# A change to a kernel

A Trainium2 kernel in Tile. Each change is traced through the code before it is run; then its result is given, and at the end why.

## The inputs

From the reference program:

~~~python
D_MODEL = 1024
BATCH = 1
SEQ = 1024
DEPTH = 1
DEC_BATCH = 8
DEC_SEQ = 16
PAST_LEN = 256
CHUNK = 64
Q_BLOCK = 2 * CHUNK
HEAD_DIM = 64
H_R = 8
H_F = 8
W_R = H_R * HEAD_DIM
W_F = H_F * HEAD_DIM
DECAY_LORA = 64
AAA_LORA = 64
GATE_LORA = 128
R_COLS = 3 * W_R + DECAY_LORA + AAA_LORA + GATE_LORA
F_COLS = 3 * W_F + H_F
G_COLS = 2 * D_MODEL
P_TOT = R_COLS + F_COLS + G_COLS
SPLIT_R = [W_R, 2 * W_R, 3 * W_R, 3 * W_R + DECAY_LORA, 3 * W_R + DECAY_LORA + AAA_LORA]
D_FF = -(-8 * D_MODEL // (3 * 256)) * 256
EPS = 1e-6
GN_EPS = 64e-5
SCALE = HEAD_DIM ** -0.5
kernel_name = "rwkv7_fox_gated_streaming_step"
_drawn_inputs = setup_inputs
def setup_inputs(seed: int = 0) -> dict:
    key = jax.random.key(seed)
    ks = iter(jax.random.split(key, 40))
    nrm = lambda shape, scale: jax.random.normal(next(ks), shape, jnp.float32) * scale
    uni = lambda shape, lo, hi: jax.random.uniform(next(ks), shape, jnp.float32, lo, hi)
    return {
        'x_prompt': nrm((BATCH, SEQ, D_MODEL), 1.0),
        'x_sample': nrm((DEC_BATCH, DEC_SEQ, D_MODEL), 1.0),
        'cache_fox_k': nrm((DEPTH, DEC_BATCH, PAST_LEN, H_F, HEAD_DIM), 1.0),
        'cache_fox_v': nrm((DEPTH, DEC_BATCH, PAST_LEN, H_F, HEAD_DIM), 1.0),
        'cache_fox_logf': jax.nn.log_sigmoid(3.0 + nrm((DEPTH, DEC_BATCH, PAST_LEN, H_F), 1.0)),
        'state_rwkv': nrm((DEPTH, DEC_BATCH, H_R, HEAD_DIM, HEAD_DIM), 0.5),
        'state_shift': nrm((DEPTH, DEC_BATCH, 1, R_COLS), 1.0),
        'norm1_g': 1.0 + nrm((DEPTH, D_MODEL), 0.1),
        'w_in': nrm((DEPTH, D_MODEL, P_TOT), D_MODEL ** -0.5),
        'rwkv_mu': uni((DEPTH, R_COLS), 0.0, 1.0),
        'rwkv_w0': uni((DEPTH, W_R), -6.5, -1.5),
        'rwkv_w2': nrm((DEPTH, DECAY_LORA, W_R), 0.1),
        'rwkv_a0': nrm((DEPTH, W_R), 0.1),
        'rwkv_a2': nrm((DEPTH, AAA_LORA, W_R), 0.5 * AAA_LORA ** -0.5),
        'rwkv_g2': nrm((DEPTH, GATE_LORA, W_R), GATE_LORA ** -0.5),
        'rwkv_k_k': 0.85 + nrm((DEPTH, W_R), 0.05),
        'rwkv_k_a': 1.0 + nrm((DEPTH, W_R), 0.05),
        'rwkv_r_k': nrm((DEPTH, H_R, HEAD_DIM), 0.1),
        'rwkv_lnx_g': 1.0 + nrm((DEPTH, W_R), 0.1),
        'rwkv_lnx_b': nrm((DEPTH, W_R), 0.01),
        'fox_bf': 3.0 + nrm((DEPTH, H_F), 0.5),
        'p_a': nrm((DEPTH, W_R, D_MODEL), W_R ** -0.5),
        'p_b': nrm((DEPTH, W_F, D_MODEL), W_F ** -0.5),
        'w_out': nrm((DEPTH, D_MODEL, D_MODEL), D_MODEL ** -0.5),
        'norm2_g': 1.0 + nrm((DEPTH, D_MODEL), 0.1),
        'w_gate': nrm((DEPTH, D_MODEL, D_FF), D_MODEL ** -0.5),
        'w_up': nrm((DEPTH, D_MODEL, D_FF), D_MODEL ** -0.5),
        'w_down': nrm((DEPTH, D_FF, D_MODEL), D_FF ** -0.5),
        'final_g': 1.0 + nrm((D_MODEL,), 0.1),
    }
def setup_inputs(seed=0):
    import zlib
    import numpy as np
    out = dict(_drawn_inputs(seed))
    spreads = {}
    factors = {'cache_fox_logf': 2.822, 'rwkv_lnx_b': 8.0}
    for name, (base, spread) in spreads.items():
        noise = np.random.default_rng([zlib.crc32(name.encode()), seed]).standard_normal(out[name].shape)
        drawn = base * np.exp(spread * noise) if base else spread * noise
        out[name] = __import__('jax').numpy.asarray(drawn.astype(out[name].dtype))
    for name, factor in factors.items():
        out[name] = (out[name] * factor).astype(out[name].dtype)
    return out
~~~

## The kernel

This version passes the check below. Parts that the changes do not touch are left out, as marked.

~~~python
import math
from contextlib import ExitStack
import concourse.bass as bass
import concourse.tile as tile
from concourse import mybir
from concourse._compat import with_exitstack
F32 = mybir.dt.float32
F32R = mybir.dt.float32r
BF16 = mybir.dt.bfloat16
AF = mybir.ActivationFunctionType
ALU = mybir.AluOpType
AX = mybir.AxisListType
PSUM = bass.MemoryType.PSUM
DRAM = bass.MemoryType.DRAM
P = 128
DM = 1024
NK = DM // P
SEQ = 1024
NB = 8
DT = 16
PAST = 256
NT = SEQ + NB * DT
NTT = NT // P
G = 384
NG = NT // G
WR = 512
RC = 1792
FC0 = RC
GC0 = RC + 1544
# ... lines 30 to 34 left out
NEG = -1.0e30
C = 64
NCH = SEQ // C
NCA = NT // C
# ... lines 39 to 45 stand in the diff
    V, S, T, GP = nc.vector, nc.scalar, nc.tensor, nc.gpsimd
    mult, add, sub = ALU.mult, ALU.add, ALU.subtract
    def dma(out, in_):
        nc.sync.dma_start(out, in_)
    def dma2(out, in_):
        nc.scalar.dma_start(out, in_)
    def pool(name, bufs=1, space=None, side=None, stack=ctx):
        kw = {}
        if space is not None:
            kw["space"] = space
        if side is not None:
# ... lines 57 to 62 stand in the diff
    g_s = dram.tile([2 * DM, NT], F32, name="g_s")
    oa_s = dram.tile([WR, NT], F32, name="oa_s")
    ob_s = dram.tile([WR, NT], F32, name="ob_s")
    qa_s = dram.tile([8, 4, SEQ], F32, name="qa_s")
# ... lines 67 to 69 left out
    ident = const.tile([P, P], F32, name="ident")
    GP.memset(ident, 0.0)
    GP.affine_select(out=ident, in_=ident, compare_op=ALU.not_equal, fill=1.0, base=0,
                     pattern=[[-1, P]], channel_multiplier=1)
    epsb = const.tile([P, 1], F32, name="epsb")
    GP.memset(epsb, EPS)
    def row_gain(pl, src, name):
        t_ = pl.tile([P, DM], F32, name=name, bufs=1)
# ... lines 78 to 85 left out
        S.activation(junk, xt, AF.Square, accum_out=ss)
        rs = small.tile([P, 1], F32, tag="rs", name="rs")
        S.activation(rs, ss, AF.Sqrt, scale=1.0 / DM, bias=epsb)
# ... lines 89 to 91 left out
    def norm_T(xt, hn, gbt, i, hi, lo, psp, pstag):
        rr = rstd_of(xt, hn)
        V.scalar_tensor_tensor(hn, in0=xt, scalar=rr, in1=gbt, op0=mult, op1=mult)
        g, j = i // 3, (i % 3) * P
        for q in range(2):
            ps = psp.tile([P, 4, P], F32, tag=pstag, name="psn")
            for kk in range(4):
                k = 4 * q + kk
                T.transpose(ps[:, kk, :], hn[:, k * P:(k + 1) * P], ident)
# ... lines 101 to 114 stand in the diff
            T.matmul(ps, wh(k), xh(k), start=(first and k == 0), stop=False)
            T.matmul(ps, wh(k), xl(k), start=False, stop=False)
            T.matmul(ps, wl(k), xh(k), start=False, stop=(last and k == nk - 1))
    st1 = ExitStack()
    wp_raw = 2
    wp1 = pool("wp1", 2, side="left", stack=st1)
# ... lines 121 to 125 left out
    stg = pool("stg", 2, side="right", stack=sth)
# ... lines 127 to 135 left out
    rp = pool("rp", 1, side="left", stack=str_)
    psr = pool("psr", 2, PSUM, side="left", stack=str_)
    ones_b = rp.tile([P, P], F32, name="ones_b")
    ones_m = rp.tile([P, P], F32, name="ones_m")
    for t_, v_ in ((ones_b, 1.0), (ones_m, 1.0 / C)):
# ... lines 141 to 148 stand in the diff
    GP.memset(bdt, 1.0)
# ... lines 150 to 160 stand in the diff
                         pattern=[[16, 4]], channel_multiplier=-1)
    GP.affine_select(out=bdt, in_=bdt, compare_op=ALU.is_ge, fill=0.0, base=0,
# ... lines 163 to 175 stand in the diff
    GP.memset(rmask[:, 1, 256:384].rearrange("p (b t) -> p b t", t=DT)[:, :, 0:1], 0.0)
    kkb = rp.tile([P, 1], F32, name="kkb")
    GP.memset(kkb, 1e-12)
    gnb = rp.tile([P, 1], F32, name="gnb")
# ... lines 180 to 183 left out
    for nm in ("rwkv_mu", "rwkv_w0", "rwkv_a0", "rwkv_k_k", "rwkv_k_a", "rwkv_lnx_g", "rwkv_lnx_b", "rwkv_r_k"):
# ... lines 185 to 191 left out
    pps = psr.tile([P, 512], F32, tag="ms", name="pps")
    T.transpose(pps[:, :r0], prow[:r0, :], ident[:r0, :r0])
    V.tensor_copy(prm[:, :r0], pps[:, :r0])
    def pc(nm, i):
        return prm[:, pcol[nm] + i:pcol[nm] + i + 1]
    omu = rp.tile([P, 14], F32, name="omu")
    V.tensor_scalar(omu, prm[:, 0:14], -1.0, 1.0, op0=mult, op1=add)
    oka = rp.tile([P, 4], F32, name="oka")
# ... lines 200 to 206 stand in the diff
    T.transpose(shps[:, :14 * NB], sh_in, ident[:14 * NB, :14 * NB])
    V.tensor_copy(shT.rearrange("p c b -> p b c"), shps[:, :14 * NB].rearrange("p (b c) -> p b c", b=NB))
    pending = []
    def flush():
# ... lines 211 to 252 stand in the diff
    def ms():
        return psr.tile([P, 512], F32, tag="ms", name="ms")
    def tt_(tag="t", bufs=NSLOT):
        return rp.tile([P, W2], F32, tag=tag, name=tag, bufs=bufs)
    def inv_tile():
        return rp.tile([P, 32, 32], F32, tag="inv", name="inv", bufs=NINV)
# ... lines 259 to 296 stand in the diff
        def per_pair(fn):
            for y, p, gs in ys:
                ps = ms()
                fn(ps[:, :G], p, gs)
        hsl = slice(2 * hf * P, 2 * (hf + 1) * P)
        lw = rp.tile([P, 2 * P], F32, tag="lw", name="lw")
        dma(lw[0:64, :], d["rwkv_w2"][0, :, hsl])
# ... lines 304 to 310 stand in the diff
        rn = tt_()
        for y, p, gs in ys:
            ps = ms()
            T.matmul(ps[:, :G], ones_b, kk[:, gs], start=True, stop=True)
            S.activation(rn[:, gs], ps[:, :G], AF.Ln, bias=kkb)
# ... lines 316 to 321 stand in the diff
            ps = ms()
            T.matmul(ps[:, :G], lw[64:128, y * P:(y + 1) * P], LT[64:128, :], start=True, stop=True)
            S.activation(a[:, gs], ps[:, :G], AF.Sigmoid, bias=pc("rwkv_a0", p))
        for y, p, gs in ys:
# ... lines 326 to 329 left out
        for y, p, gs in ys:
# ... lines 331 to 337 left out
        V.tensor_tensor(sw, dd, sw, op=sub)
        e3 = tt_()
        S.activation(e3, dd, AF.Exp, scale=KAPPA)
        e1 = sw
        S.activation(e1, sw, AF.Exp, scale=-KAPPA)
        e2 = dd
        S.activation(e2, dd, AF.Exp, scale=-KAPPA)
        dmn = rp.tile([P, 2, NC6], F32, tag="dmn", name="dmn", bufs=2)
        S.activation(dmn[:, :, 0:ncp], cm[:, :, 0:ncp], AF.Exp, scale=-KAPPA)
        sc = rp.tile([P, 2, NC6], F32, tag="sc", name="sc", bufs=2)
        e24 = dd4
# ... lines 349 to 369 stand in the diff
        bv = tt_()
        for y, p, gs in ys:
# ... lines 372 to 390 stand in the diff
            qs = slice(32 * q, 32 * q + 32)
            t0 = 32 * (q % 2)
            S.copy(dg[qs, 0:NC12, :], gab[qs, :, t0:t0 + 32])
        L = inv_tile()
# ... lines 395 to 398 left out
        for s in range(31):
            n, m = 31 - s, s + 1
            tmp = rp.tile([P, 256], F32, tag="tmp", name="tmp", bufs=2)
            tv = tmp[:, :n * m].rearrange("p (t j) -> p t j", j=m)
# ... lines 403 to 408 stand in the diff
        x3 = ch3(xt)
        for q in range(4):
            qs = slice(32 * q, 32 * q + 32)
# ... lines 412 to 417 left out
        ps = ms()
# ... lines 419 to 425 left out
        ps = ms()
# ... lines 427 to 429 left out
                         x3[h0 + 32:h0 + 64, c, 32:64], start=True, stop=True)
        for h0 in (0, 64):
            S.copy(x3[h0:h0 + 32, :, 32:64], ps[h0:h0 + 32, :NC12 * 32].rearrange("p (c t) -> p c t", t=32))
# ... lines 433 to 442 stand in the diff
            if c % 3 == 0:
                yps = psr.tile([P, 2, 3, C], F32, tag="y", name="yps", bufs=1)
            return yps
        def yout(c):
            if c % 3 == 2:
                S.copy(y4[:, :, c - 2:c + 1, :], yps)
        def solve_u(cp, c):
            w_sb = rp.tile([P, 2, 64], F32, tag="w_sb", name="w_sb", bufs=2)
            V.tensor_copy(w_sb, cp[:, 0])
# ... lines 452 to 492 stand in the diff
                ps = ms()
                for b in range(NB):
                    for hs in HS:
                        T.matmul(ps[hs, b * 64:(b + 1) * 64], src[hs, y, b, :], ident[hs, hs], start=True, stop=True)
                S.copy(dst[:, y].rearrange("p b j -> p (b j)"), ps)
        if g == 2:
            sraw = inv_tile().rearrange("p a b -> p (a b)").rearrange("p (y b j) -> p y b j", y=2, b=NB)
            for y, p, gs in ys:
                dma(sraw[:, y], d["state_rwkv"][0, :, 2 * p:2 * p + 2].rearrange("b h i j -> (h i) b j"))
            S0 = inv_tile().rearrange("p a b -> p (a b)").rearrange("p (y b j) -> p y b j", y=2, b=NB)
            values_first(sraw, S0)
            so = inv_tile().rearrange("p a b -> p (a b)").rearrange("p (y b j) -> p y b j", y=2, b=NB)
            for cc in range(2):
# ... lines 506 to 547 stand in the diff
                dma2(o["state_s"][0, :, 2 * p:2 * p + 2].rearrange("b h i j -> (h i) b j"), sf[:, y])
            ps = ms()
            for y in range(2):
                for hs in HS:
                    T.matmul(ps[hs, y * 64:(y + 1) * 64], st[hs, y], ident[hs, hs], start=True, stop=True)
            sp_ = rp.tile([P, 2, 64], F32, tag="w_sb", name="sp_", bufs=2)
# ... lines 554 to 559 stand in the diff
            T.matmul(ps[:, :G], ones_m, yT[:, gs], start=True, stop=True)
            V.tensor_tensor(yT[:, gs], yT[:, gs], ps[:, :G], op=sub)
        S.activation(sq, yT, AF.Square)
        for y, p, gs in ys:
# ... lines 564 to 566 left out
        S.activation(sq, sq, AF.Exp, scale=-0.5)
        V.tensor_tensor(yT, yT, sq, op=mult)
        for y, p, gs in ys:
            V.tensor_scalar(yT[:, gs], yT[:, gs], pc("rwkv_lnx_g", p), pc("rwkv_lnx_b", p), op0=mult, op1=add)
        V.tensor_tensor(yT, yT, bv, op=add)
        for y, p, gs in ys:
# ... lines 573 to 580 left out
    def forget_tile():
        x = lfp.tile([P, NTT * 8], F32, name="fx")
        e = lfp.tile([P, NTT * 8], F32, name="fe")
        y = lfp.tile([P, NTT * 8], F32, name="fy")
        def evac(g, ps):
            s_ = stg.tile([P, G], F32, tag="sg", name="sg")
            V.tensor_scalar(s_[:8, :], ps[:8, :G], bf8, None, op0=add)
            def later():
                pt = psg.tile([P, 512], F32, tag="gm", name="lfps")
                for j in range(3):
# ... lines 591 to 597 stand in the diff
            S.activation(e, e, AF.Exp)
            V.tensor_scalar(y, e, 1.0, None, op0=add)
            S.activation(lf2, y, AF.Ln)
            V.scalar_tensor_tensor(e, in0=y, scalar=-1.0, in1=e, op0=add, op1=sub)
            V.reciprocal(y, y)
            V.tensor_tensor(e, e, y, op=mult)
            V.tensor_tensor(lf2, lf2, e, op=sub)
# ... lines 605 to 611 stand in the diff
            s_ = stg.tile([P, G], F32, tag="sg", name="sg")
            if kind == "q":
                S.activation(s_, ps[:, :G], AF.Copy, scale=0.125)
                dma2(q_s[ct * P:(ct + 1) * P, g * G:(g + 1) * G], s_)
                return
            S.copy(s_, ps[:, :G])
            if kind == "k":
                dma2(k_s[ct * P:(ct + 1) * P, g * G:(g + 1) * G], s_)
            def later():
                pt = psg.tile([P, 3, P], F32, tag="gm", name="pt")
                for j in range(3):
                    T.transpose(pt[:, j, :], s_[:, j * P:(j + 1) * P], ident)
                t_ = stg.tile([P, 3, P], F32, tag="tg", name="tg")
                V.tensor_copy(t_, pt)
                op = o[kind + "_p"][0, 0].rearrange("(i p) h e -> p i (h e)", p=P)
                n = 3 if g < 2 else 2
                dma2(op[:, 3 * g:3 * g + n, ct * P:(ct + 1) * P], t_[:, 0:n, :])
                if g == 2:
                    dma2(o[kind + "_s"][0].rearrange("b t h e -> (b t) (h e)")[:, ct * P:(ct + 1) * P], t_[:, 2, :])
# ... lines 631 to 665 stand in the diff
    shr = rp.tile([126, P], F32, name="shr")
    V.tensor_copy(shr, shps[:126, 0:P])
    sh_tmp = dram.tile([126, P], F32, name="sh_tmp")
    dma2(sh_tmp, shr)
# ... lines 670 to 675 left out
    with tc.tile_pool(name="cum", bufs=1, side="left") as fp:
# ... lines 677 to 684 left out
        cc = fp.tile([8, SEQ], F32, name="cc")
        V.tensor_tensor_scan(cc, one, lr, 0.0, op0=mult, op1=add)
# ... lines 687 to 690 left out
        V.tensor_tensor(cl, cc, ch, op=sub)
# ... lines 692 to 704 left out
    GP.affine_select(out=cmask0, in_=cmask0, compare_op=ALU.is_ge, fill=NEG, base=0,
                     pattern=[[-1, P]], channel_multiplier=1)
# ... lines 707 to 709 left out
        hs = slice(h * 64, (h + 1) * 64)
        kr = fx.tile([P, SEQ], F32, tag="raw", name=f"kr{h}", bufs=4)
# ... lines 712 to 717 left out
        qr = fx.tile([P, SEQ], F32, tag="raw", name=f"qr{h}", bufs=4)
# ... lines 719 to 725 left out
        for src, dst in ((qa_s, qb), (ka_s, kb)):
            ar = fx.tile([68, SEQ], F32, tag="raw", name=f"ar{h}", bufs=4)
# ... lines 728 to 734 left out
        V.tensor_tensor(vl, vr, vh.bitcast(F32), op=sub)
# ... lines 736 to 741 left out
        nm = fx.tile([P, nb], F32, tag=f"nm{nb}", name="nm", bufs=3)
# ... lines 743 to 746 left out
            ps = psf.tile([P, 512], F32, tag="sc", name="sc", bufs=2)
# ... lines 748 to 757 left out
        for b, (ps, k0, k1, w) in enumerate(parts):
# ... lines 759 to 784 left out
    def sample_attention():
        with tc.tile_pool(name="fs", bufs=1, side="left") as fs:
# ... lines 787 to 822 left out
            for b in range(NB):
# ... lines 824 to 841 left out
                sp = psf.tile([P, 512], F32, tag="sc", name="sps", bufs=2)
# ... lines 843 to 848 left out
                nm = fs.tile([P, 1], F32, tag="nms", name="nms", bufs=2)
# ... lines 850 to 869 left out
                S.copy(oT[:, :, b * DT:(b + 1) * DT], ops[:, 0:64].rearrange("p (c t) -> p c t", t=DT))
            dma2(ob_s.rearrange("(c p) t -> p c t", p=P)[:, :, SEQ:NT], oT)
    for h in range(8):
        hd = head_load(h)
# ... lines 874 to 883 stand in the diff
    wp_raw = 3
    wp2 = pool("wp2", 4, side="left")
    act = pool("act", 6, side="left")
    with tc.tile_pool(name="mo", bufs=1, side="right") as mo, \
            tc.tile_pool(name="psm", bufs=2, space=PSUM) as psm:
        oh, ol = {}, {}
        for g in range(NG):
            for x, src in (("a", oa_s), ("b", ob_s)):
                raw = mo.tile([P, 4, G], F32, tag="oraw", name="oraw", bufs=1)
# ... lines 893 to 899 left out
        for ct in range(8):
            cs = slice(ct * P, (ct + 1) * P)
            raw = wp2.tile([P, NK, P], F32, tag="raw", name="raw_p", bufs=wp_raw)
            dma(raw[:, 0:4, :], d["p_a"][0, :, cs].rearrange("(k p) m -> p k m", p=P))
            dma(raw[:, 4:8, :], d["p_b"][0, :, cs].rearrange("(k p) m -> p k m", p=P))
            hi = wp2.tile([P, NK, P], F32R, tag="hi", name="hi_p")
            lo = wp2.tile([P, NK, P], F32R, tag="lo", name="lo_p")
            S.copy(hi, raw)
            V.tensor_tensor(lo, raw, hi.bitcast(F32), op=sub)
            for g in range(NG):
                gs = slice(g * G, (g + 1) * G)
                sg = {}
                pss = {}
                for y, x in enumerate("ab"):
                    sg[x] = mo.tile([P, G], F32, tag="gt" + x, name="gt" + x, bufs=2)
# ... lines 915 to 925 left out
    with tc.tile_pool(name="wo", bufs=2, side="right") as wo, \
            tc.tile_pool(name="pso", bufs=2, space=PSUM) as pso:
        Q = 256
        for q in range(4):
            hi = wo.tile([P, NK, Q], F32R, tag="hi", name="hi_o")
            lo = wo.tile([P, NK, Q], F32R, tag="lo", name="lo_o")
# ... lines 932 to 994 left out
        prev = None
# ... lines 996 to 1035 left out
~~~

## The check

Each version is built for the chip and then run in the instruction-level simulator with its race detector on. The run must end, and the outputs must be finite and agree with the reference within bounds. A version can fail by a data race, a semaphore race, a deadlock, NaN or inf, wrong values, a read of memory that it has not written, or a refusal by the build. The simulator fills memory that was never written with NaN and refuses most reads of bytes that still belong to an earlier tile. Tile gives a tile its slot at its first write; tiles of one tag take their slots in the order in which the code first writes them, while other ready work may be reordered; a deadlock over slots is found when the kernel is built. The race detector takes semaphore waits and drains, with what follows from them, as order. Queue order serves between TensorE's matmuls and transposes, except in the row-tile case below; on another engine it does not order a compute instruction's write after an earlier compute instruction's read, whatever the distance. It also counts as data races, when nothing orders them, two engines on one PSUM bank and 32-partition quadrant, reads included; two matmuls from different row tiles of one tiling mode into one bank and quadrant; and two Pool instructions in which different Q7 cores both read or both write the same 16 partitions, the cores being counted from each operand's start partition. A wait on an engine's compute instruction covers its earlier compute instructions. Most reads of SBUF or PSUM bytes last written under another tensor's name are refused, padding included.

## Change 1, to the kernel above

~~~diff
--- before.py
+++ after.py
@@ -39,7 +39,7 @@
 NSLOT = 11
 NU = 4
 NINV = 2
-FILL = (2, 2, 2, 2, 2, 3)
+NLO = 2
 @with_exitstack
 def hybrid_kernel(ctx: ExitStack, tc: tile.TileContext, d, o):
     nc = tc.nc
@@ -57,6 +57,7 @@
             kw["side"] = side
         return stack.enter_context(tc.tile_pool(name=name, bufs=bufs, **kw))
     dram = pool("dram", 1, DRAM)
+    u_s = dram.tile([RC, NT], F32, name="u_s")
     q_s = dram.tile([WR, NT], F32, name="q_s")
     k_s = dram.tile([WR, NT], F32, name="k_s")
     v_s = dram.tile([NT, WR], F32, name="v_s")
@@ -101,14 +102,14 @@
             hs = hi[g][:, 4 * q:4 * q + 4, j:j + P]
             S.copy(hs, ps)
             V.tensor_tensor(lo[g][:, 4 * q:4 * q + 4, j:j + P], ps, hs.bitcast(F32), op=sub)
-    def load_w(wp, src, K, M, name, c0=0, hi=None, lo=None):
+    def load_w(wp, src, K, M, name, c0=0, hi=None, lo=None, eng=V):
         raw = wp.tile([P, K, M], F32, tag="raw", name="raw_" + name, bufs=wp_raw)
         dma(raw, src)
         if hi is None:
             hi = wp.tile([P, K, M], F32R, tag="hi", name="hi_" + name)
             lo = wp.tile([P, K, M], F32R, tag="lo", name="lo_" + name)
         S.copy(hi[:, :, c0:c0 + M], raw)
-        V.tensor_tensor(lo[:, :, c0:c0 + M], raw, hi[:, :, c0:c0 + M].bitcast(F32), op=sub)
+        eng.tensor_tensor(lo[:, :, c0:c0 + M], raw, hi[:, :, c0:c0 + M].bitcast(F32), op=sub)
         return hi, lo
     def mm3(ps, wh, wl, xh, xl, nk, first=True, last=True):
         for k in range(nk):
@@ -141,8 +142,8 @@
         GP.memset(t_, 0.0)
         GP.memset(t_[0:64, 0:64], v_)
         GP.memset(t_[64:128, 64:128], v_)
-    gmask = rp.tile([P, 2, 2, C], F32, name="gmask")
-    gmask_s = rp.tile([P, 2, 2, C], F32, name="gmask_s")
+    gmask = rp.tile([P, 2, C], F32, name="gmask")
+    gmask_s = rp.tile([P, 2, C], F32, name="gmask_s")
     bdt = rp.tile([P, 4, C], F32, name="bdt")
     bds = rp.tile([P, 4], F32, name="bds")
     GP.memset(gmask, 1.0)
@@ -150,11 +151,10 @@
     GP.memset(bds, 1.0)
     for h0 in (0, 64):
         hs = slice(h0, h0 + 64)
-        for x in range(2):
-            for y in range(2):
-                GP.affine_select(out=gmask[hs, x, y, :], in_=gmask[hs, x, y, :],
-                                 compare_op=ALU.is_ge, fill=0.0, base=(-1 if y == 0 else 0),
-                                 pattern=[[1, C]], channel_multiplier=-1)
+        for y in range(2):
+            GP.affine_select(out=gmask[hs, y, :], in_=gmask[hs, y, :],
+                             compare_op=ALU.is_ge, fill=0.0, base=(-1 if y == 0 else 0),
+                             pattern=[[1, C]], channel_multiplier=-1)
         GP.affine_select(out=bds[hs, :], in_=bds[hs, :], compare_op=ALU.is_ge, fill=0.0, base=0,
                          pattern=[[-16, 4]], channel_multiplier=1)
         GP.affine_select(out=bds[hs, :], in_=bds[hs, :], compare_op=ALU.is_ge, fill=0.0, base=15,
@@ -163,13 +163,13 @@
                      pattern=[[-16, 4], [1, C]], channel_multiplier=0)
     GP.affine_select(out=bdt, in_=bdt, compare_op=ALU.is_ge, fill=0.0, base=15,
                      pattern=[[16, 4], [-1, C]], channel_multiplier=0)
-    for x in range(2):
-        for y in range(2):
-            V.tensor_tensor(gmask_s[:, x, y, :].rearrange("p (b t) -> p b t", b=4),
-                            gmask[:, x, y, :].rearrange("p (b t) -> p b t", b=4),
-                            bds.unsqueeze(2).broadcast_to([P, 4, 16]), op=mult)
-    gm_p = gmask.rearrange("p x y t -> p (x y t)")
-    gm_s = gmask_s.rearrange("p x y t -> p (x y t)")
+    for y in range(2):
+        V.tensor_tensor(gmask_s[:, y, :].rearrange("p (b t) -> p b t", b=4),
+                        gmask[:, y, :].rearrange("p (b t) -> p b t", b=4),
+                        bds.unsqueeze(2).broadcast_to([P, 4, 16]), op=mult)
+    id2 = rp.tile([P, C], F32, name="id2")
+    GP.tensor_copy(id2[0:64, :], ident[0:64, 0:64])
+    GP.tensor_copy(id2[64:128, :], ident[64:128, 64:128])
     rmask = rp.tile([P, 2, G], BF16, name="rmask")
     GP.memset(rmask, 1.0)
     GP.memset(rmask.rearrange("p u (c t) -> p u c t", t=C)[:, :, :, 0:1], 0.0)
@@ -200,7 +200,6 @@
     V.tensor_scalar(oka, prm[:, pcol["rwkv_k_a"]:pcol["rwkv_k_a"] + 4], -1.0, 1.0, op0=mult, op1=add)
     shT = rp.tile([P, 14, NB], F32, name="shT")
     sho = rp.tile([P, 14, 9], F32, name="sho")
-    carry = [rp.tile([P, 14], F32, name=f"carry{g}") for g in range(2)]
     sh_in = rp.tile([14 * NB, P], F32, name="sh_in")
     dma(sh_in, d["state_shift"][0, :, 0, :].rearrange("b (c p) -> (b c) p", p=P))
     shps = psr.tile([P, 512], F32, tag="ms", name="shps")
@@ -211,42 +210,57 @@
         while pending:
             pending.pop(0)()
     def w_in_tile(c0, M):
-        return load_w(wp1, d["w_in"][0, :, c0:c0 + M].rearrange("(k p) m -> p k m", p=P), NK, M, f"c{c0}")
+        return load_w(wp1, d["w_in"][0, :, c0:c0 + M].rearrange("(k p) m -> p k m", p=P), NK, M, f"c{c0}", eng=GP)
     def gemm_chunk(hi, lo, M, g):
         ps = psg.tile([P, 512], F32, tag="gm", name="gm")
         mm3(ps[:M, :G], lambda k: hi[:, k, :], lambda k: lo[:, k, :],
             lambda k: h_hi[g][:, k, :], lambda k: h_lo[g][:, k, :], NK)
         return ps
-    def gemm_fm(c0, M, evac):
-        hi, lo = w_in_tile(c0, M)
-        for g in range(NG):
-            ps = gemm_chunk(hi, lo, M, g)
+    def gemm_fm(c0, M, evac, done=None):
+        w = []
+        def chunk(g):
+            if g == 0:
+                w.extend(w_in_tile(c0, M))
+            ps = gemm_chunk(w[0], w[1], M, g)
             flush()
             evac(g, ps)
-    def rwkv_tile(g, ct, u):
-        hi, lo = w_in_tile(ct * P, P)
-        ps = gemm_chunk(hi, lo, P, g)
-        flush()
+            if g == NG - 1 and done is not None:
+                pending.append(done)
+        return [lambda g=g: chunk(g) for g in range(NG)]
+    fq = []
+    def D(n):
+        for _ in range(n):
+            if fq:
+                fq.pop(0)()
+    def rwkv_tile(ct):
         mu, om = prm[:, ct:ct + 1], omu[:, ct:ct + 1]
-        n = G if g < 2 else SEQ - 2 * G
-        sh = rp.tile([P, 1 + G + 8], F32, tag="sh", name=f"sh{ct}_{g}", bufs=2)
-        if g == 0:
-            GP.memset(sh[:, 0:1], 0.0)
-        else:
-            GP.tensor_copy(sh[:, 0:1], carry[g - 1][:, ct:ct + 1])
-        S.activation(sh[:, 1:1 + n], ps[:, :n], AF.Copy, scale=mu)
-        V.scalar_tensor_tensor(u[:, 0:n], in0=ps[:, :n], scalar=om, in1=sh[:, 0:n], op0=mult, op1=add)
-        if g < 2:
-            GP.tensor_copy(carry[g][:, ct:ct + 1], sh[:, G:G + 1])
-            return
-        us = u[:, n:G].rearrange("p (b t) -> p b t", t=DT)
-        shs = sh[:, 1 + n:1 + n + NB * 17].rearrange("p (b t) -> p b t", t=17)
-        pss = ps[:, n:G].rearrange("p (b t) -> p b t", t=DT)
-        GP.tensor_scalar(shs[:, :, 0], shT[:, ct, :], mu, None, op0=mult)
-        S.activation(shs[:, :, 1:17], pss, AF.Copy, scale=mu)
-        V.scalar_tensor_tensor(us, in0=pss, scalar=om, in1=shs[:, :, 0:16], op0=mult, op1=add)
-        V.tensor_copy(sho[:, ct, 0:1], ps[:, n - 1:n])
-        V.tensor_copy(sho[:, ct, 1:9], pss[:, :, 15])
+        prev = []
+        def evac(g, ps):
+            n = G if g < 2 else SEQ - 2 * G
+            u = stg.tile([P, G], F32, tag="sg", name="su")
+            sh = stg.tile([P, 1 + G + 8], F32, tag="sh", name=f"sh{ct}_{g}", bufs=2)
+            if g == 0:
+                GP.memset(sh[:, 0:1], 0.0)
+            else:
+                GP.tensor_copy(sh[:, 0:1], prev[-1][:, G:G + 1])
+            prev.append(sh)
+            S.activation(sh[:, 1:1 + n], ps[:, :n], AF.Copy, scale=mu)
+            V.scalar_tensor_tensor(u[:, 0:n], in0=ps[:, :n], scalar=om, in1=sh[:, 0:n], op0=mult, op1=add)
+            if g == 2:
+                us = u[:, n:G].rearrange("p (b t) -> p b t", t=DT)
+                shs = sh[:, 1 + n:1 + n + NB * 17].rearrange("p (b t) -> p b t", t=17)
+                pss = ps[:, n:G].rearrange("p (b t) -> p b t", t=DT)
+                GP.tensor_scalar(shs[:, :, 0], shT[:, ct, :], mu, None, op0=mult)
+                S.activation(shs[:, :, 1:17], pss, AF.Copy, scale=mu)
+                V.scalar_tensor_tensor(us, in0=pss, scalar=om, in1=shs[:, :, 0:16], op0=mult, op1=add)
+                V.tensor_copy(sho[:, ct, 0:1], ps[:, n - 1:n])
+                V.tensor_copy(sho[:, ct, 1:9], pss[:, :, 15])
+            if ct == 12:
+                S.activation(u[0:64, :], u[0:64, :], AF.Tanh)
+            elif ct == 13:
+                S.activation(u, u, AF.Sigmoid)
+            dma2(u_s[ct * P:(ct + 1) * P, g * G:(g + 1) * G], u)
+        return gemm_fm(ct * P, P, evac)
     W2 = 2 * G
     NC6 = G // C
     NC12 = 2 * NC6
@@ -259,38 +273,28 @@
     def ch3(t_):
         return t_.rearrange("p (c t) -> p c t", t=C)
     HS = (slice(0, 64), slice(64, 128))
-    def tok_major(src):
-        src3 = ch3(src)
-        dst = tt_()
-        for n0 in range(0, NC12, 6):
-            ps = ms()
-            for c in range(6):
-                for hs in HS:
-                    T.matmul(ps[hs, c * C:(c + 1) * C], src3[hs, n0 + c, :], ident[hs, hs], start=True, stop=True)
-            S.copy(dst[:, n0 * C:(n0 + 6) * C], ps[:, :6 * C])
-        return dst
-    lora = {}
+    OP = (HS[1], HS[0])
+    def turn(ps, out, src3, i, c, hd, by):
+        T.matmul(ps[out, c * C:(c + 1) * C], src3[HS[hd], i, :], by, start=True, stop=True)
     states = {}
-    def rwkv_gemm_lora(g):
-        for nm, ct in (("T", 12), ("G", 13)):
-            t_ = rp.tile([P, G], F32, tag="lo" + nm, name=f"lo{nm}{g}", bufs=2)
-            rwkv_tile(g, ct, t_)
-            if nm == "T":
-                S.activation(t_[0:64, :], t_[0:64, :], AF.Tanh)
-            else:
-                S.activation(t_, t_, AF.Sigmoid)
-            lora[nm, g] = t_
-    def rwkv_gemm(g, hf):
+    unit_d = (1, 1, 0, 1, 0, 2, 1, 1, 0, 1, 0, 1, 0, 1)
+    fox_d = 2
+    def unit_load(g, hf):
+        gs = slice(g * G, (g + 1) * G)
         us = []
-        for x in range(3):
+        for x in (1, 2, 0):
             u = tt_("u", NU)
-            for y in range(2):
-                rwkv_tile(g, 4 * x + 2 * hf + y, u[:, y * G:(y + 1) * G])
+            r0_ = (4 * x + 2 * hf) * P
+            dma(u.rearrange("p (y t) -> p y t", y=2), u_s[r0_:r0_ + 2 * P, gs].rearrange("(y p) t -> p y t", p=P))
             us.append(u)
+        for ct in (12, 13):
+            t_ = rp.tile([P, G], F32, tag=f"lo{ct}", name=f"lo{ct}", bufs=NLO)
+            dma(t_, u_s[ct * P:(ct + 1) * P, gs])
+            us.append(t_)
         return us
-    def rwkv_unit(g, hf, us):
-        ur, uk, uv = us
-        LT, LG = lora["T", g], lora["G", g]
+    loaded = []
+    def rwkv_unit(g, hf, us, nu):
+        uk, uv, ur, LT, LG = us
         prs = (2 * hf, 2 * hf + 1)
         ys = [(y, p, slice(y * G, (y + 1) * G)) for y, p in enumerate(prs)]
         ncp = NC6 if g < 2 else 4
@@ -304,7 +308,18 @@
         dma(lw[64:128, :], d["rwkv_a2"][0, :, hsl])
         lg = rp.tile([P, 2 * P], F32, tag="lg", name="lg")
         dma(lg, d["rwkv_g2"][0, :, hsl])
-        vt = tok_major(uv)
+        SV = [ch3(tt_()) for _ in range(2)]
+        UV = [ch3(tt_()) for _ in range(2)]
+        uv3 = ch3(uv)
+        for n0 in range(0, NC12, 6):
+            ps = ms()
+            for c in range(6):
+                for hd in range(2):
+                    turn(ps, OP[hd], uv3, n0 + c, c, hd, ident[HS[hd], HS[hd]])
+            for hd in range(2):
+                S.copy(SV[hd][OP[hd], n0:n0 + 6, :], ps[OP[hd], :6 * C].rearrange("p (c t) -> p c t", t=C))
+        for hd in range(2):
+            GP.tensor_copy(UV[hd][OP[hd]], SV[hd][OP[hd]])
         kk = tt_()
         for y, p, gs in ys:
             S.activation(kk[:, gs], uk[:, gs], AF.Square, scale=pc("rwkv_k_k", p))
@@ -316,6 +331,7 @@
         S.activation(rn, rn, AF.Exp, scale=-0.5)
         for y, p, gs in ys:
             V.scalar_tensor_tensor(kk[:, gs], in0=uk[:, gs], scalar=pc("rwkv_k_k", p), in1=rn[:, gs], op0=mult, op1=mult)
+        D(unit_d[0])
         a = tt_()
         sw = tt_()
         for y, p, gs in ys:
@@ -349,21 +365,31 @@
         S.copy(sc[:, :, 0:ncp].unsqueeze(3), e24[:, :, 0:ncp, C - 1:C])
         V.tensor_tensor(sc[:, :, 0:ncp - 1], sc[:, :, 0:ncp - 1], dmn[:, :, 1:ncp], op=mult)
         if g == 2:
+            V.memset(sc[:, :, ncp:], 1.0)
+        dsc = tt_()
+        GP.tensor_tensor(dsc.rearrange("p (x c t) -> p x c t", x=2, t=C),
+                         id2.unsqueeze(1).unsqueeze(1).broadcast_to([P, 2, NC6, C]),
+                         sc.unsqueeze(3).broadcast_to([P, 2, NC6, C]), op=mult)
+        dsc3 = ch3(dsc)
+        if g == 2:
             scs = rp.tile([P, 2, NB], F32, tag="scs", name="scs", bufs=1)
             S.copy(scs.unsqueeze(3), dd.rearrange("p (x r) -> p x r", x=2)[:, :, 256:G]
                    .rearrange("p x (b t) -> p x b t", t=DT)[:, :, :, DT - 1:DT])
+        D(unit_d[1])
         k2 = tt_()
         for y, p, gs in ys:
             V.tensor_scalar(k2[:, gs], a[:, gs], pc("rwkv_k_a", p), oka[:, p:p + 1], op0=mult, op1=add)
         V.tensor_tensor(k2, k2, uk, op=mult)
         V.tensor_tensor(a, a, e3, op=mult)
-        AR = rp.tile([P, NC12, 2, C], F32, tag="AR", name="AR", bufs=1)
+        TT = rp.tile([P, NC12, 2, 2, C], F32, tag="TT", name="TT", bufs=1)
         bh = tt_()
         V.scalar_tensor_tensor(bh, in0=kk, scalar=-1.0, in1=a, op0=mult, op1=mult)
-        V.tensor_tensor(AR[:, :, 0, :], ch3(kk), ch3(e1), op=mult)
+        for hd in range(2):
+            V.tensor_tensor(TT[HS[hd], :, hd, 0, :], ch3(kk)[HS[hd]], ch3(e1)[HS[hd]], op=mult)
         kh = tt_()
         V.tensor_tensor(kh, k2, e3, op=mult)
-        V.tensor_tensor(AR[:, :, 1, :], ch3(ur), ch3(e2), op=mult)
+        for hd in range(2):
+            GP.tensor_tensor(TT[HS[hd], :, hd, 1, :], ch3(ur)[HS[hd]], ch3(e2)[HS[hd]], op=mult)
         rk = tt_()
         for y, p, gs in ys:
             V.scalar_tensor_tensor(rk[:, gs], in0=ur[:, gs], scalar=pc("rwkv_r_k", p), in1=k2[:, gs], op0=mult, op1=mult)
@@ -372,19 +398,27 @@
             ps = ms()
             T.matmul(ps[:, :G], ones_b, rk[:, gs], start=True, stop=True)
             V.tensor_tensor(bv[:, gs], ps[:, :G], uv[:, gs], op=mult)
-        bk = (ch3(bh), ch3(kh))
-        GM = rp.tile([P, NC12, 4, C], F32, tag="GM", name="GM", bufs=1)
-        for c0 in range(0, NC12, 2):
-            ps = psr.tile([P, 2, 2, 2 * C], F32, tag="ms", name="gram")
-            for c in range(2):
-                for x in range(2):
-                    for hs in HS:
-                        T.matmul(ps[hs, c, x, :], bk[x][hs, c0 + c, :], AR[hs, c0 + c, :, :], start=True, stop=True)
-            mk = gm_s if (g == 2 and c0 % NC6 == 4) else gm_p
-            V.tensor_tensor(GM[:, c0:c0 + 2].rearrange("p c x t -> p c (x t)"), ps.rearrange("p c x t -> p c (x t)"),
-                            mk.unsqueeze(1).broadcast_to([P, 2, 4 * C]), op=mult)
-        bt3, kt3, vt3 = ch3(tok_major(bh)), ch3(tok_major(kh)), ch3(vt)
-        gab, grb, gak, grk = (GM[:, :, x, :] for x in range(4))
+        D(unit_d[6])
+        bh3, kh3 = ch3(bh), ch3(kh)
+        GB = rp.tile([P, NC12, 2, C], F32, tag="GB", name="GB", bufs=1)
+        def masked(dst, src, c0, hs):
+            n0 = 0
+            while n0 < 4:
+                late = g == 2 and (c0 + n0) % NC6 >= 4
+                n1 = n0 + 1
+                while n1 < 4 and (g == 2 and (c0 + n1) % NC6 >= 4) == late:
+                    n1 += 1
+                mk = (gmask_s if late else gmask)[hs].unsqueeze(1).broadcast_to([hs.stop - hs.start, n1 - n0, 2, C])
+                V.tensor_tensor(dst[:, n0:n1], src[hs, n0:n1], mk, op=mult)
+                n0 = n1
+        for c0 in range(0, NC12, 4):
+            ps = psr.tile([P, 4, 2, C], F32, tag="ms", name="gramb")
+            for c in range(4):
+                for hd in range(2):
+                    T.matmul(ps[HS[hd], c], bh3[HS[hd], c0 + c, :], TT[HS[hd], c0 + c, hd], start=True, stop=True)
+            masked(GB[:, c0:c0 + 4], ps, c0, slice(0, P))
+            D(unit_d[2 + c0 // 4])
+        gab, grb = GB[:, :, 0, :], GB[:, :, 1, :]
         dg = inv_tile()
         GP.memset(dg[:, NC12:, :], 0.0)
         for q in range(4):
@@ -403,6 +437,25 @@
             V.tensor_tensor(tv, L[:, s + 1:, s:s + 1].broadcast_to([P, n, m]),
                             X[:, s:s + 1, 0:m].broadcast_to([P, n, m]), op=mult)
             V.tensor_tensor(X[:, s + 1:, 0:m], X[:, s + 1:, 0:m], tv, op=add)
+        for c0 in range(0, NC12, 4):
+            ps = psr.tile([P, 4, 2, C], F32, tag="ms", name="gramk")
+            for c in range(4):
+                for hd in range(2):
+                    T.matmul(ps[OP[hd], c], kh3[HS[hd], c0 + c, :], TT[HS[hd], c0 + c, hd], start=True, stop=True)
+            for hd in range(2):
+                masked(TT[OP[hd], c0:c0 + 4, hd], ps, c0, OP[hd])
+        KB = []
+        for hd in range(2):
+            t_ = ch3(tt_())
+            for n0 in range(0, NC12, 6):
+                ps = ms()
+                for c in range(6):
+                    by = dsc3[HS[hd], n0 + c, :]
+                    turn(ps, HS[hd], bh3, n0 + c, c, hd, by)
+                    turn(ps, OP[hd], kh3, n0 + c, c, hd, by)
+                S.copy(t_[:, n0:n0 + 6, :], ps[:, :6 * C].rearrange("p (c t) -> p c t", t=C))
+            KB.append(t_)
+        D(unit_d[5])
         XL = inv_tile()
         V.transpose(XL, X)
         xt = tt_()
@@ -433,10 +486,13 @@
         yT = tt_()
         y4 = yT.rearrange("p (x c t) -> p x c t", x=2, t=C)
         st = states.get(hf)
-        if st is not None:
-            s1 = rp.tile([P, 2, 64], F32, tag=f"st{hf}", name="st", bufs=2)
-            V.tensor_tensor(s1, st, dmn[:, :, 0:1].broadcast_to([P, 2, 64]), op=mult)
-            st = s1
+        SV4 = [t_.rearrange("p (y c) j -> p y c j", y=2) for t_ in SV]
+        UV4 = [t_.rearrange("p (y c) j -> p y c j", y=2) for t_ in UV]
+        for hd, hs in enumerate(HS):
+            if st is None:
+                GP.memset(SV4[hd][hs, :, 0, :], 0.0)
+            else:
+                V.tensor_tensor(SV4[hd][hs, :, 0, :], st[hs], dmn[hs, :, 0:1].broadcast_to([64, 2, 64]), op=mult)
         yps = None
         def yslot(c, n):
             nonlocal yps
@@ -452,41 +508,36 @@
             for y in range(2):
                 for hs in HS:
                     T.matmul(cp[hs, 1, y], x3[hs, y * NC6 + c, :], w_sb[hs, y], start=True, stop=True)
-            u_sb = rp.tile([P, 2, 64], F32, tag="u_sb", name="u_sb", bufs=2)
-            V.tensor_copy(u_sb, cp[:, 1])
-            return u_sb
+            for hd, hs in enumerate(HS):
+                V.tensor_copy(UV4[hd][hs, :, c, :], cp[hs, 1])
         for c in range(ncp):
             cp = psr.tile([P, 3, 2, 64], F32, tag="ch", name="cp")
-            has = st is not None
             for y in range(2):
                 i = y * NC6 + c
-                for hs in HS:
-                    T.matmul(cp[hs, 0, y], gak[hs, i, :], vt3[hs, i, :], start=True, stop=not has)
-                    if has:
-                        T.matmul(cp[hs, 0, y], AR[hs, i, 0, :], st[hs, y], start=False, stop=True)
-            u_sb = solve_u(cp, c)
+                for hd, hs in enumerate(HS):
+                    T.matmul(cp[hs, 0, y], TT[:, i, hd, 0, :], SV[hd][:, i, :], start=True, stop=True)
+            sts = rp.tile([P, 2, 64], F32, tag="sts", name="sts", bufs=2)
+            for hd, hs in enumerate(HS):
+                GP.tensor_tensor(sts[hs], SV4[hd][hs, :, c, :], sc[hs, :, c:c + 1].broadcast_to([64, 2, 64]), op=mult)
+            solve_u(cp, c)
             for y in range(2):
                 i = y * NC6 + c
-                for hs in HS:
-                    T.matmul(cp[hs, 2, y], kt3[hs, i, :], vt3[hs, i, :], start=True, stop=False)
-                    T.matmul(cp[hs, 2, y], bt3[hs, i, :], u_sb[hs, y], start=False, stop=True)
-            ns = rp.tile([P, 2, 64], F32, tag=f"st{hf}", name="st", bufs=2)
-            scb = sc[:, :, c:c + 1].broadcast_to([P, 2, 64])
-            if has:
-                V.tensor_tensor(ns, cp[:, 2], st, op=add)
-                V.tensor_tensor(ns, ns, scb, op=mult)
+                for hd, hs in enumerate(HS):
+                    T.matmul(cp[hs, 2, y], KB[hd][:, i, :], UV[hd][:, i, :], start=True, stop=True)
+            if c + 1 < ncp:
+                for hd, hs in enumerate(HS):
+                    V.tensor_tensor(SV4[hd][hs, :, c + 1, :], cp[hs, 2], sts[hs], op=add)
             else:
-                V.tensor_tensor(ns, cp[:, 2], scb, op=mult)
+                st = rp.tile([P, 2, 64], F32, tag=f"st{hf}", name="st", bufs=2)
+                V.tensor_tensor(st, cp[:, 2], sts, op=add)
             Y = yslot(c, ncp)
             for y in range(2):
                 i = y * NC6 + c
-                for hs in HS:
-                    T.matmul(Y[hs, y, c % 3], vt3[hs, i, :], grk[hs, i, :], start=True, stop=False)
-                    if has:
-                        T.matmul(Y[hs, y, c % 3], st[hs, y], AR[hs, i, 1, :], start=False, stop=False)
-                    T.matmul(Y[hs, y, c % 3], u_sb[hs, y], grb[hs, i, :], start=False, stop=True)
+                for hd, hs in enumerate(HS):
+                    T.matmul(Y[hs, y, c % 3], SV[hd][:, i, :], TT[:, i, hd, 1, :], start=True, stop=False)
+                    T.matmul(Y[hs, y, c % 3], UV[hd][hs, i, :], grb[hs, i, :], start=False, stop=True)
             yout(c)
-            st = ns
+            D(unit_d[7 + c])
         states[hf] = st
         def values_first(src, dst):
             for y in range(2):
@@ -506,42 +557,40 @@
                 c = 4 + cc
                 bsl = slice(4 * cc, 4 * cc + 4)
                 am = tt_()[:, 0:512].rearrange("p (y b t) -> p y b t", y=2, b=4)
-                vm = tt_()[:, 0:512].rearrange("p (y b t) -> p y b t", y=2, b=4)
                 bm = bds.unsqueeze(2).broadcast_to([P, 4, 64])
                 for y in range(2):
                     i = y * NC6 + c
-                    V.tensor_tensor(am[:, y], AR[:, i, 0, :].unsqueeze(1).broadcast_to([P, 4, C]), bdt, op=mult)
-                    V.tensor_tensor(vm[:, y], vt3[:, i, :].unsqueeze(1).broadcast_to([P, 4, 64]), bm, op=mult)
+                    for hd, hs in enumerate(HS):
+                        V.tensor_tensor(am[hs, y], TT[hs, i, hd, 0, :].unsqueeze(1).broadcast_to([64, 4, C]), bdt[hs], op=mult)
                 cp = psr.tile([P, 3, 2, 64], F32, tag="ch", name="cps")
                 for y in range(2):
                     i = y * NC6 + c
-                    for hs in HS:
-                        T.matmul(cp[hs, 0, y], gak[hs, i, :], vt3[hs, i, :], start=True, stop=False)
+                    for hd, hs in enumerate(HS):
+                        T.matmul(cp[hs, 0, y], TT[OP[hd], i, hd, 0, :], SV[hd][OP[hd], i, :], start=True, stop=False)
                         for b in range(4):
                             T.matmul(cp[hs, 0, y], am[hs, y, b, :], S0[hs, y, 4 * cc + b, :], start=False, stop=(b == 3))
-                u_sb = solve_u(cp, c)
-                um = tt_()[:, 0:512].rearrange("p (y b t) -> p y b t", y=2, b=4)
-                for y in range(2):
-                    V.tensor_tensor(um[:, y], u_sb[:, y].unsqueeze(1).broadcast_to([P, 4, 64]), bm, op=mult)
+                solve_u(cp, c)
                 for y in range(2):
                     i = y * NC6 + c
+                    uvm = tt_()[:, 0:512].rearrange("p (h b t) -> p h b t", h=2, b=4)
                     Z = psr.tile([P, 512], F32, tag="ms", name="zs")[:, 0:256]
-                    for hs in HS:
-                        T.matmul(Z[hs], kt3[hs, i, :], vm[hs, y], start=True, stop=False)
-                        T.matmul(Z[hs], bt3[hs, i, :], um[hs, y], start=False, stop=True)
+                    for hd, hs in enumerate(HS):
+                        V.tensor_tensor(uvm[:, hd], UV[hd][:, i, :].unsqueeze(1).broadcast_to([P, 4, 64]), bm, op=mult)
+                        T.matmul(Z[hs], KB[hd][:, i, :], uvm[:, hd], start=True, stop=True)
                     sn = so[:, y, bsl, :]
                     V.tensor_tensor(sn, Z.rearrange("p (b i) -> p b i", b=4), S0[:, y, bsl, :], op=add)
                     V.tensor_tensor(sn, sn, scs[:, y, bsl].unsqueeze(2).broadcast_to([P, 4, 64]), op=mult)
                 Y = yslot(c, NC6)
                 for y in range(2):
                     i = y * NC6 + c
-                    for hs in HS:
-                        T.matmul(Y[hs, y, c % 3], vt3[hs, i, :], grk[hs, i, :], start=True, stop=False)
+                    for hd, hs in enumerate(HS):
+                        T.matmul(Y[hs, y, c % 3], SV[hd][OP[hd], i, :], TT[OP[hd], i, hd, 1, :], start=True, stop=False)
                         for b in range(4):
                             T.matmul(Y[hs, y, c % 3, b * DT:(b + 1) * DT], S0[hs, y, 4 * cc + b, :],
-                                     AR[hs, i, 1, b * DT:(b + 1) * DT], start=False, stop=False)
-                        T.matmul(Y[hs, y, c % 3], u_sb[hs, y], grb[hs, i, :], start=False, stop=True)
+                                     TT[hs, i, hd, 1, b * DT:(b + 1) * DT], start=False, stop=False)
+                        T.matmul(Y[hs, y, c % 3], UV[hd][hs, i, :], grb[hs, i, :], start=False, stop=True)
                 yout(c)
+                D(unit_d[7 + c])
             sf = inv_tile().rearrange("p a b -> p (a b)").rearrange("p (y b j) -> p y b j", y=2, b=NB)
             values_first(so, sf)
             for y, p, gs in ys:
@@ -554,6 +603,9 @@
             S.copy(sp_, ps[:, 0:128].rearrange("p (y j) -> p y j", y=2))
             for y, p, gs in ys:
                 dma2(o["state_p"][0, 0, 2 * p:2 * p + 2].rearrange("h i j -> (h i) j"), sp_[:, y])
+        D(unit_d[13])
+        if nu is not None:
+            loaded.append(unit_load(*nu))
         sq = tt_()
         for y, p, gs in ys:
             ps = ms()
@@ -591,7 +643,6 @@
                     T.transpose(pt[:, j * 8:(j + 1) * 8], s_[:8, j * P:(j + 1) * P], ident[:8, :8])
                 V.tensor_copy(x[:, g * 24:(g + 1) * 24], pt[:, :24])
             pending.append(later)
-        gemm_fm(FC0 + 3 * WR, 8, evac)
         def finish():
             lf2 = lf.rearrange("p i h -> p (i h)")
             V.scalar_tensor_tensor(e, in0=x, scalar=-1.0, in1=x, op0=mult, op1=ALU.min)
@@ -605,7 +656,7 @@
             V.scalar_tensor_tensor(lf2, in0=x, scalar=0.0, in1=lf2, op0=ALU.min, op1=sub)
             dma2(o["lf_p"][0, 0].rearrange("(i p) h -> p i h", p=P), lf[:, 0:8, :])
             dma2(o["lf_s"][0].rearrange("b t h -> (b t) h"), lf[:, 8, :])
-        pending.append(finish)
+        return gemm_fm(FC0 + 3 * WR, 8, evac, finish)
     def qkv_tile(kind, ct):
         c0 = FC0 + {"q": 0, "k": WR, "v": 2 * WR}[kind] + ct * P
         def evac(g, ps):
@@ -631,35 +682,30 @@
                 if kind == "v":
                     dma2(v_s[:, ct * P:(ct + 1) * P].rearrange("(i p) m -> p i m", p=P)[:, 3 * g:3 * g + 3, :], t_)
             pending.append(later)
-        gemm_fm(c0, P, evac)
+        return gemm_fm(c0, P, evac)
     def gate_tile(ct):
         def evac(g, ps):
             s_ = stg.tile([P, G], F32, tag="sg", name="sg")
             S.copy(s_, ps[:, :G])
             dma2(g_s[ct * P:(ct + 1) * P, g * G:(g + 1) * G], s_)
-        gemm_fm(GC0 + ct * P, P, evac)
-    others = [lambda: forget_tile()]
-    others += [lambda ct=ct: qkv_tile("q", ct) for ct in range(4)]
-    others += [lambda ct=ct: qkv_tile("k", ct) for ct in range(4)]
-    others += [lambda ct=ct: qkv_tile("v", ct) for ct in range(4)]
-    others += [lambda ct=ct: gate_tile(ct) for ct in range(16)]
-    def fill(n):
-        for _ in range(n):
-            if others:
-                others.pop(0)()
+        return gemm_fm(GC0 + ct * P, P, evac)
+    for ct in (12, 13) + tuple(4 * x + y for x in range(3) for y in range(2)):
+        fq += rwkv_tile(ct)
+    D(len(fq))
+    for ct in (4 * x + y for x in range(3) for y in range(2, 4)):
+        fq += rwkv_tile(ct)
+    fq += forget_tile()
+    for kind in "qkv":
+        for ct in range(4):
+            fq += qkv_tile(kind, ct)
+    for ct in range(16):
+        fq += gate_tile(ct)
     units = [(g, hf) for g in range(NG) for hf in range(2)]
-    pre = {}
-    def gemm_unit(i):
-        g, hf = units[i]
-        if hf == 0:
-            rwkv_gemm_lora(g)
-        pre[i] = rwkv_gemm(g, hf)
-    gemm_unit(0)
+    nxt = unit_load(*units[0])
     for i, (g, hf) in enumerate(units):
-        rwkv_unit(g, hf, pre[i])
-        if i + 1 < len(units):
-            gemm_unit(i + 1)
-        fill(FILL[i])
+        cur = nxt
+        rwkv_unit(g, hf, cur, units[i + 1] if i + 1 < len(units) else None)
+        nxt = loaded.pop() if loaded else None
     flush()
     shps = ms()
     T.transpose(shps[:126, 0:P], sho.rearrange("p c n -> p (c n)"), ident)
@@ -874,10 +920,10 @@
         for g in range(2):
             pts = [prompt_scores(4 * g + j, *hd[:4]) for j in range(4)]
             prompt_pv(h, g, pts, *hd[4:])
-        fill(1)
+            D(fox_d)
     stx.close()
     sample_attention()
-    fill(len(others))
+    D(len(fq))
     stf.close()
     sth.close()
     st1.close()
~~~

### Trace

**Step 1, the hunks in order.**
- Constants: `FILL` goes, `NLO = 2` comes.
- DRAM: new tile `u_s` of `[RC, NT]`.
- `load_w` takes `eng`; `w_in_tile` passes `GP`.
- Masks lose one axis: `[P, 2, C]`. New `id2` is filled from `ident` by GP.
- `carry` goes; `prev` in `rwkv_tile` replaces it, with `sh` in `stg` at 2 bufs.
- `gemm_fm` returns three closures; `fq` and `D(n)` run them.
- `rwkv_tile` writes `u_s` through `dma2`. `tok_major` goes; `turn` comes.
- `unit_load` reads `u_s` into tags `u` (4), `lo12` and `lo13` (2).
- `rwkv_unit`: `SV`, `UV`, `dsc`, `KB` in tag `t` (11 slots); `TT` and `GB` replace `AR` and `GM`; grams use tag `ms`.
- Chunk loop: state in `SV4`, u in `UV4`, stacked K=128 matmuls, `sts`.
- Sample part: `am` from TT, `uvm`, products over `OP[hd]` rows.
- Tail: `D(unit_d[13])`, then `loaded.append(unit_load(*nu))`.
- Driver: a first full drain, then a longer queue; `D(fox_d)` in attention.

**Step 2, masks, `id2`, `eng=GP`.** GP reads `raw` and `hi` in SBUF and writes `lo` in SBUF, so the ban on GpSimd in PSUM is respected. `id2[64:128]` copies `ident[64:128, 64:128]`, partitions unchanged; both halves are written before `dsc`. The mask does not depend on x, so dropping x loses nothing.

**Step 3, `sh` and the carry.** For g=0 column 0 is zeroed. For g=1 column 0 comes from `prev[-1][:, G:G+1]`, column 384 of g=0, written by the activation over `1:385`. For g=2, n=256 and the sample part occupies 257..392, which is 136 = 8*17 columns in a tile 393 wide. With 2 bufs the previous tile is still held. One tile's closures keep their order in `fq`. This closes.

**Step 4, who writes `u_s` before each load?** The first fill queues ct 12, 13, 0, 1, 4, 5, 8, 9. That is 8*3 = 24 closures, and `D(len(fq))` runs them all. `unit_load(0,0)` reads x=1: ct 4,5; x=2: ct 8,9; x=0: ct 0,1; and 12, 13. All of these are written.

The second fill queues ct 2, 3, 6, 7, 10, 11, each as g=0,1,2. Positions are: ct2 1-3, ct3 4-6, ct6 7-9, ct7 10-12, ct10 13-15, ct11 16-18. Nothing runs them except `D`.

Unit 0 has g=0 and ncp=6. Its calls are: `unit_d[0]` 1, `[1]` 1, `[6]` 1, `[2..4]` 0+1+0, `[5]` 2, `[7..12]` 1+0+1+0+1+0, `[13]` 1. The sum is 1+1+1+1+2+3+1 = 10. Closure 10 is ct7 with g=0.

Then `loaded.append(unit_load(*nu))` runs with nu = `units[1]` = (0, 1). Its `r0_ = (4 * x + 2 * hf) * P` gives:
- x=1: ct 6,7, columns 0..383. Written by closures 7 and 10.
- x=2: ct 10,11. Their g=0 closures are 13 and 16, not yet issued.
- x=0: ct 2,3. Written.

**Step 5, can something else cover rows 1280..1535?** Could reordering bring the writes forward? Dependencies are recorded as the code issues them, so the load stands before the later `dma2` writes, and those become writes after a read. `flush()` runs only `pending`, and rwkv tiles give no `done`. The only writer of `u_s` is `dma2(u_s[ct * P:...` in `evac`. The read `dma(u.rearrange(...), u_s[r0_:r0_ + 2 * P, gs]...)` with r0_ = 1280 therefore takes 256 rows by 384 columns that nothing has written. The tile `uv` of unit 1 feeds `turn` and `bv`. This is a certain read of unwritten DRAM.

Unit 2 is (1,0), written by the first drain. Unit 3's load comes after 30 closures, past 18, so only unit 1 is hit.

**Step 6, tag `t` over 11 slots.** At `bh` the live tiles are SV 2, UV 2, kk, a, sw, dd, e3, dsc, k2, which makes 11, and `bh` wants another. Does this lock? The TT row 0 products need only kk and sw and do not depend on `bh`; such ready work may be taken first, which frees sw. After `bh`, kk and a are free for `kh` and `rk`. Hidden lines around 331 could hold another slot and cannot be counted. The printed lines show no certain lock.

**Step 7, legality in the prompt loop.** Each gram is 4*2*64*4 = 2048 bytes, one bank. In `gramb`, hd=0 uses rows 0-63 into 0-63 and hd=1 the others. In `gramk` and SV the outputs are crossed but still in distinct quadrants. In one KB bank all products come from row half hd. The K=128 product over SV and TT reads state and V values stacked with masked rows, all written. UV rows `hs` come from `solve_u`, rows `OP` from the GP copy. For c=0 with no state the `memset` covers SV4. These hold.

**Step 8, sample part, g=2.** `cp[hs, 0, y]` first gets `TT[OP[hd], i, hd, 0, :]` with `SV[hd][OP[hd], i, :]`, then `am[hs, ...]` with `S0[hs, ...]`. For hd=0 these are rows 64-127, then rows 0-63, both 64-row tiles, into one bank and the same quadrants. The Trainium skill's PSUM page says such writes from different row tiles of one mode collide, and only queue order stands between them. `Y` in the sample loop has the same pattern: `SV[hd][OP[hd]]`, then `S0[hs]`. This is a second fault, reached only at unit 4.

**Step 9, space.** TT is 12288 bytes against AR's 6144, and GB 6144 against GM's 12288. The remaining changes are small beside the removed `sh` in `rp` and `carry`. No total can be formed.

**Step 10, weighing.** The unwritten load of ct 10 and 11 stands on every schedule, in unit 1's input. The row-tile conflict comes later, in unit 4. The lock over `t` is possible only through hidden lines. If the DRAM read is not refused at once, it surfaces as NaN, yet its nature is a read of never-written memory. The forecast is that the version fails with such a read.

Verdict before the run: it reads memory that it has not written, or goes out of bounds (chance of passing: 3 in 100).

### Result

The version produced NaN or inf.

~~~text
NonfiniteError: u_s_57 has 98304 nan elements, 100%
~~~

## Trying a fix

Steps 4 and 5 found it: `u_s_57`'s 98304 NaN elements, 100%, are 256 rows by 384 columns, ct 10 and 11 at g=0. Draining those tiles first makes unit 0's ten closures suffice. Step 8's row-tile conflict also needs K=128 products with state rows zeroed.

~~~diff
--- before.py
+++ after.py
@@ -494,4 +494,6 @@
             else:
                 V.tensor_tensor(SV4[hd][hs, :, 0, :], st[hs], dmn[hs, :, 0:1].broadcast_to([64, 2, 64]), op=mult)
+            if g == 2:
+                V.memset(SV4[hd][hs, :, ncp:, :], 0.0)
         yps = None
         def yslot(c, n):
@@ -567,5 +569,5 @@
                     i = y * NC6 + c
                     for hd, hs in enumerate(HS):
-                        T.matmul(cp[hs, 0, y], TT[OP[hd], i, hd, 0, :], SV[hd][OP[hd], i, :], start=True, stop=False)
+                        T.matmul(cp[hs, 0, y], TT[:, i, hd, 0, :], SV[hd][:, i, :], start=True, stop=False)
                         for b in range(4):
                             T.matmul(cp[hs, 0, y], am[hs, y, b, :], S0[hs, y, 4 * cc + b, :], start=False, stop=(b == 3))
@@ -585,5 +587,5 @@
                     i = y * NC6 + c
                     for hd, hs in enumerate(HS):
-                        T.matmul(Y[hs, y, c % 3], SV[hd][OP[hd], i, :], TT[OP[hd], i, hd, 1, :], start=True, stop=False)
+                        T.matmul(Y[hs, y, c % 3], SV[hd][:, i, :], TT[:, i, hd, 1, :], start=True, stop=False)
                         for b in range(4):
                             T.matmul(Y[hs, y, c % 3, b * DT:(b + 1) * DT], S0[hs, y, 4 * cc + b, :],
@@ -690,8 +692,8 @@
             dma2(g_s[ct * P:(ct + 1) * P, g * G:(g + 1) * G], s_)
         return gemm_fm(GC0 + ct * P, P, evac)
-    for ct in (12, 13) + tuple(4 * x + y for x in range(3) for y in range(2)):
+    for ct in (12, 13) + tuple(4 * x + y for x in range(3) for y in range(2)) + (10, 11):
         fq += rwkv_tile(ct)
     D(len(fq))
-    for ct in (4 * x + y for x in range(3) for y in range(2, 4)):
+    for ct in (2, 3, 6, 7):
         fq += rwkv_tile(ct)
     fq += forget_tile()
~~~

The second queue now starts with ct 2, 3, 6, 7; its tenth closure writes ct 7 at g=0, exactly the last row block that unit 1 loads. Six units still run 60 closures against 51 before the gates. The zeroed rows add nothing to the sample sums and leave only one 64-row tile per quadrant beside K=128 products. No slot is added. The remaining risk is a hidden Pool race, such as `sc` read by `dsc` and `sts`. Chance of passing: 66 in 100.

The patched version passed the check.

The run confirms that no load of `u_s` yields NaN now; nothing ran on a chip. The load fault is cured. The row-tile hunks passed, but no run tested them alone. The first drain grows from 24 to 30 closures, so the code issues ct 10 and 11 before unit 0 and no longer in between the parts of the units. Unit 1's load has no spare closure: one fewer in `unit_d` would leave ct 7 at g=0 unwritten. The feared Pool race did not show.

## Why change 1 failed

The deciding rule comes from the code order: in straight code like this, a dependency that Tile records from the accesses cannot point at a write that the code issues later. Before the change `rwkv_gemm` computed its `u` tiles itself and returned them to `rwkv_unit`, so no unit could start on values whose producers had not been issued.

A chip would be harmed too: the DMA would load whatever the HBM held as v, and wrong values would follow (not run).

The trace in hindsight. The forecast had the cause right; it classed the failure as a refused read, while the run reported NaN, which step 10 allowed for. Steps 4 and 5 decided it.

One remark of step 9 is off: `sh` is not saved but moved from `rp` to `stg` at the same size, 2 buffers 393 columns wide, so it is no reserve against the other changes. The forecast did not rest on it.

Step 6 rested on left-out lines. The failing version was built and ran until the NaN, and a deadlock over slots is found when the kernel is built, so that doubt about tag `t` is settled.

Step 8's second fault was never reported by a run, so it is likely, not shown. It would be 64-row tiles `OP[hd]` then `HS[hd]` into one bank and quadrant. The patched version does not have it: the first product into `cp[hs, 0, y]` and into `Y` takes 128 rows, with the state rows of `SV` zeroed, and the later ones take 64 rows of `hs`, so no two row tiles of one mode meet there.

To carry over. When producers move into a queue drained by counts and pass data through DRAM scratch, count the closures run before each load, and compare with the queue position of every row and column block the load reads.
